# A change to a kernel

A Trainium2 kernel in Tile. Each change is traced through the code before it is run; then its result is given, and at the end why.

## The inputs

From the reference program:

~~~python
D_MODEL = 1024
BATCH = 1
SEQ = 512
DEPTH = 1
DEC_BATCH = 8
DEC_SEQ = 8
PAST_LEN = 4096
PAGE_SIZE = 128
N_HEADS_A = 8
HEAD_DK = 128
HEAD_DV = 128
D_QK = N_HEADS_A * HEAD_DK
D_VA = N_HEADS_A * HEAD_DV
D_CONV = 2 * D_QK + D_VA
CONV_W = 4
DELTA_CHUNK = 64
MLP_CHUNK = 128
N_GROUPS_B = 8
D_B = 1024
GROUP_DIM_B = D_B // N_GROUPS_B
D_FF = ((8 * D_MODEL // 3 + 255) // 256) * 256
SPLIT_POINTS = (D_CONV,
                D_CONV + D_VA,
                D_CONV + D_VA + N_HEADS_A,
                D_CONV + D_VA + 2 * N_HEADS_A,
                D_CONV + D_VA + 2 * N_HEADS_A + 2 * D_B)
D_IN = D_CONV + D_VA + 2 * N_HEADS_A + 2 * D_B + 2 * D_MODEL
kernel_name = "hybrid_gdn_chunkmlp_decoder_step"
_drawn_inputs = setup_inputs
def setup_inputs(seed: int = 0) -> dict:
    key = jax.random.key(seed)
    ks = jax.random.split(key, 24)
    f32 = jnp.float32
    def nrm(k, shape, scale):
        return jax.random.normal(k, shape, f32) * scale
    def gain(k, shape):
        return 1.0 + 0.05 * jax.random.normal(k, shape, f32)
    dt = jax.random.uniform(ks[8], (DEPTH, N_HEADS_A), f32, 0.001, 0.1)
    return {
        "x_prompt": nrm(ks[0], (BATCH, SEQ, D_MODEL), 1.0),
        "x_sample": nrm(ks[1], (DEC_BATCH, DEC_SEQ, D_MODEL), 1.0),
        "state_delta": nrm(ks[2], (DEPTH, DEC_BATCH, N_HEADS_A, HEAD_DK, HEAD_DV), 0.1),
        "state_conv": nrm(ks[3], (DEPTH, DEC_BATCH, CONV_W - 1, D_CONV), 1.0),
        "norm_pre_mix": gain(ks[4], (DEPTH, D_MODEL)),
        "w_in": nrm(ks[5], (DEPTH, D_MODEL, D_IN), D_MODEL ** -0.5),
        "conv_w": nrm(ks[6], (DEPTH, CONV_W, D_CONV), CONV_W ** -0.5),
        "a_log": jnp.log(jax.random.uniform(ks[7], (DEPTH, N_HEADS_A), f32, 1.0, 16.0)),
        "dt_bias": jnp.log(jnp.expm1(dt)),
        "delta_norm_w": gain(ks[9], (DEPTH, HEAD_DV)),
        "sgu_ln_w": gain(ks[10], (DEPTH, D_B)),
        "sgu_ln_b": nrm(ks[11], (DEPTH, D_B), 0.02),
        "w_spatial": nrm(ks[12], (DEPTH, N_GROUPS_B, MLP_CHUNK, MLP_CHUNK), MLP_CHUNK ** -0.5),
        "b_spatial": 1.0 + 0.1 * jax.random.normal(ks[13], (DEPTH, N_GROUPS_B, MLP_CHUNK), f32),
        "w_proj_a": nrm(ks[14], (DEPTH, D_VA, D_MODEL), D_VA ** -0.5),
        "w_proj_b": nrm(ks[15], (DEPTH, D_B, D_MODEL), D_B ** -0.5),
        "w_out": nrm(ks[16], (DEPTH, D_MODEL, D_MODEL), D_MODEL ** -0.5),
        "norm_post_mix": gain(ks[17], (DEPTH, D_MODEL)),
        "norm_pre_ffn": gain(ks[18], (DEPTH, D_MODEL)),
        "w_ffn_in": nrm(ks[19], (DEPTH, D_MODEL, 2 * D_FF), D_MODEL ** -0.5),
        "w_ffn_out": nrm(ks[20], (DEPTH, D_FF, D_MODEL), D_FF ** -0.5),
        "norm_post_ffn": gain(ks[21], (DEPTH, D_MODEL)),
    }
def setup_inputs(seed=0):
    import zlib
    import numpy as np
    out = dict(_drawn_inputs(seed))
    spreads = {}
    factors = {'sgu_ln_b': 2.835}
    for name, (base, spread) in spreads.items():
        noise = np.random.default_rng([zlib.crc32(name.encode()), seed]).standard_normal(out[name].shape)
        drawn = base * np.exp(spread * noise) if base else spread * noise
        out[name] = __import__('jax').numpy.asarray(drawn.astype(out[name].dtype))
    for name, factor in factors.items():
        out[name] = (out[name] * factor).astype(out[name].dtype)
    return out
~~~

## The kernel

This version passes the check below. Parts that the changes do not touch are left out, as marked.

~~~python
from contextlib import ExitStack
import concourse.bass as bass
import concourse.tile as tile
from concourse import mybir
F32 = mybir.dt.float32
F32R = mybir.dt.float32r
BF16 = mybir.dt.bfloat16
AF = mybir.ActivationFunctionType
ALU = mybir.AluOpType
P = 128
D = 1024
KT = 8
NS = 64
NP = 512
T = NS + NP
SPL = NS + 2 * P
HF = (slice(0, SPL), slice(SPL, T))
H = 8
DFF = 2816
FT = DFF // P
NB = 32
EPS = 1e-6
C_Q, C_K, C_V, C_Z, C_AB, C_U, C_VM, C_GA, C_GB = 0, 1024, 2048, 3072, 4096, 4112, 5136, 6160, 7184
CONSTS = ["ident", "ones", "triu", "mneg", "triu_s", "ones_s", "mneg_s", "tril_s", "seqm", "seqm4"]
def _host_consts():
    import numpy as np
    i = np.arange(P)
    s = np.arange(NS)
    same = (s[:, None] // 8) == (s[None, :] // 8)
    up = i[:, None] <= i[None, :]
    ups = same & (s[:, None] <= s[None, :])
    parts = {
        "ident": np.eye(P),
        "ones": np.ones((P, P)),
        "triu": up,
# ... lines 36 to 39 left out
        "tril_s": ups.T,
        "seqm4": (s[:, None] // 8) % 4 == np.arange(4)[None, :],
        "seqm": (s[:, None] // 8) == np.arange(8)[None, :],
    }
    off, cols = {}, 0
# ... lines 45 to 48 left out
    for n in CONSTS:
        o, (r, c) = off[n]
        out[:r, o:o + c] = parts[n]
    return out, off
HOST_CONSTS, CONST_OFF = _host_consts()
def tcol(t):
    return (0, NS) if t == 0 else (NS + P * (t - 1), P)
def build(tc, I, O):
    with ExitStack() as ctx:
        _build(ctx, tc, I, O)
def _build(ctx, tc, I, O):
    nc = tc.nc
    V, S, G, TE = nc.vector, nc.scalar, nc.gpsimd, nc.tensor
    ld = nc.sync.dma_start
    st = nc.gpsimd.dma_start
    x_p, x_s = I["x_prompt"][0], I["x_sample"].rearrange("s t d -> (s t) d")
    w_in = I["w_in"][0]
    def pool(name, bufs, **kw):
        return tc.tile_pool(name=name, bufs=bufs, **kw)
    cst = ctx.enter_context(pool("cst", 1))
    wp = ctx.enter_context(pool("wp", 2))
    xk = ctx.enter_context(pool("xk", 2))
    evp = ctx.enter_context(pool("evp", 6))
    gcx = ExitStack()
    gcp = gcx.enter_context(pool("gcp", 1))
    mm = ctx.enter_context(pool("mm", 3, space=bass.MemoryType.PSUM))
    pg = ctx.enter_context(pool("pg", 5, space=bass.MemoryType.PSUM))
    dr = ctx.enter_context(pool("dr", 1, space=bass.MemoryType.DRAM))
    def mmt():
        return mm.tile([P, 512], F32, name="mmps", tag="mmps")
    def bank():
        return pg.tile([P, 512], F32, name="bank", tag="bank")
    def ev(w=T):
        return evp.tile([P, 603], F32, name="ev", tag="ev")[:, :w]
    def tt(out, a, b, op):
        V.tensor_tensor(out=out, in0=a, in1=b, op=op)
    def stt(out, a, s, b, op0, op1):
        V.scalar_tensor_tensor(out=out, in0=a, scalar=s, in1=b, op0=op0, op1=op1)
    def ts(out, a, s1, op0, s2=None, op1=None):
        if op1 is None:
            V.tensor_scalar(out=out, in0=a, scalar1=s1, scalar2=None, op0=op0)
        else:
            V.tensor_scalar(out=out, in0=a, scalar1=s1, scalar2=s2, op0=op0, op1=op1)
    def act(out, a, f, scale=1.0, accum=None):
        S.activation(out=out, in_=a, func=f, scale=scale, accum_out=accum)
    def rsqrt(out, a, eps, tmp, root=None):
        ts(a, a, eps, ALU.add)
        act(out, a, AF.Sqrt)
        V.reciprocal(out=out, in_=out)
        tt(tmp, out, out, ALU.mult)
        tt(tmp, tmp, a, ALU.mult)
        ts(tmp, tmp, -0.5, ALU.mult, 1.5, ALU.add)
        tt(out, out, tmp, ALU.mult)
        if root is not None:
            tt(root, out, a, ALU.mult)
    ident = cst.tile([P, P], F32, name="ident")
    con = gcp.tile([P, HOST_CONSTS.shape[1] - P], F32, name="con")
    def c(n):
        o, (r, w) = CONST_OFF[n]
        return con[:r, o - P:o - P + w]
    ph0 = ExitStack()
    p0 = ph0.enter_context(pool("p0", 3))
    xt0 = {}
    npm = p0.tile([P, D], F32, name="npm", bufs=1)
    for t in range(5):
        _, n = tcol(t)
        xt0[t] = p0.tile([P, D], F32, name=f"xt{t}", tag="xt", bufs=5)
        ld(out=xt0[t][:n], in_=x_s if t == 0 else x_p[(t - 1) * P:t * P])
        if t == 0:
            st(out=npm, in_=I["norm_pre_mix"][0].partition_broadcast(P))
            S.dma_start(out=ident, in_=I["consts"][:, 0:P])
    st(out=con, in_=I["consts"][:, P:])
    feat = p0.tile([P, P], F32, name="feat", bufs=1)
    st(out=feat[0:96], in_=I["conv_w"][0].rearrange("t (n f) -> (t n) f", f=P))
    st(out=feat[96:97], in_=I["delta_norm_w"])
    fcol = gcp.tile([P, 97], F32, name="fcol")
    def convc(tap, tile_i):
        return fcol[:, tap * 24 + tile_i:tap * 24 + tile_i + 1]
    dnw = fcol[:, 96:97]
    dtb = gcp.tile([P, 2, H], F32, name="dtb")
    st(out=dtb[:, 0], in_=I["dt_bias"][0].partition_broadcast(P))
    st(out=dtb[:, 1], in_=I["a_log"][0].partition_broadcast(P))
    def norm_tile(src, n, junk, sm):
        src = src if isinstance(src, list) else [src]
        w = D // len(src)
        ss = sm.tile([P, 5], F32, name="ss", tag="ss", bufs=4)
        for q, a in enumerate(src):
            act(junk[:n, q * w:(q + 1) * w], a[:n], AF.Square, scale=1.0 / 32.0, accum=ss[:n, 3 * q:3 * q + 1])
        if len(src) == 2:
            tt(ss[:n, 0:1], ss[:n, 0:1], ss[:n, 3:4], ALU.add)
        rsqrt(ss[:n, 1:2], ss[:n, 0:1], EPS, ss[:n, 2:3])
        return ss[:, 1:2]
    def split_fm(src, t, hi, lo):
        o, n = tcol(t)
        for q in range(2):
            ps = bank()
            pv = ps.rearrange("p (a b) -> p a b", b=P)[:, :, :n]
            for j in range(4):
                k = 4 * q + j
                TE.transpose(pv[:, j], src[:n, k * P:(k + 1) * P], ident[:n, :n])
            ks = slice(4 * q, 4 * q + 4)
            S.copy(out=hi[:, ks, o:o + n], in_=pv)
            tt(lo[:, ks, o:o + n], pv, hi[:, ks, o:o + n], ALU.subtract)
    def big(p, nm, tag):
        return p.tile([P, KT, T], F32R, name=nm, tag=tag)
    def fm_tiles(p, nm, tag):
        return big(p, nm + "h", tag), big(p, nm + "l", tag)
    def cols(a):
        return [a[:, k] for k in range(KT)]
    XH_, XL_ = fm_tiles(xk, "x", "xk")
    for t in range(5):
        _, n = tcol(t)
        junk = p0.tile([P, D], F32, name="junk", tag="junk", bufs=1)
        r = norm_tile(xt0[t], n, junk, p0)
        xs = p0.tile([P, D], F32, name="xs", tag="xs", bufs=2)
        stt(xs[:n], xt0[t][:n], r[:n], npm[:n], ALU.mult, ALU.mult)
        split_fm(xs, t, XH_, XL_)
    xh, xl = cols(XH_), cols(XL_)
    ps = bank()
    TE.transpose(ps[:, 0:97], feat[0:97], ident[0:97, 0:97])
    S.copy(out=fcol, in_=ps[:, 0:97])
    ph0.close()
    def wsplit(raw, hi, lo):
        S.copy(out=hi, in_=raw)
        tt(lo, raw, hi, ALU.subtract)
    def wunit(w, col, k0, nk):
        raw = wp.tile([P, KT, P], F32, name="wraw", tag="wraw", bufs=2)
        ld(out=raw[:, :nk], in_=w[k0 * P:(k0 + nk) * P, col:col + P].rearrange("(k p) m -> p k m", p=P))
        hi = wp.tile([P, KT, P], F32R, name="whi", tag="whi")
        lo = wp.tile([P, KT, P], F32R, name="wlo", tag="wlo")
        wsplit(raw[:, :nk], hi[:, :nk], lo[:, :nk])
        return hi, lo
    def fm(w, col, hi, lo, evac, nk=KT):
        def part(ps, hf, wh, wl, k0, n):
            for j in range(n):
                k = k0 + j
                for i, (a, b) in enumerate(((wh, hi), (wh, lo), (wl, hi))):
                    TE.matmul(ps, lhsT=a[:, j, :], rhs=b[k][:, HF[hf]],
                              start=(k == 0 and i == 0), stop=(k == nk - 1 and i == 2))
        full = [mmt(), mmt()]
        pss = [full[0][:, :SPL], full[1][:, :T - SPL]]
        for k0 in range(0, nk, KT):
            n = min(KT, nk - k0)
            wh, wl = wunit(w, col, k0, n)
            for hf in range(2):
                part(pss[hf], hf, wh, wl, k0, n)
                if k0 + n == nk:
                    evac(hf, pss[hf], HF[hf])
    def split(src, hi, lo):
        S.copy(out=hi, in_=src)
        tt(lo, src, hi, ALU.subtract)
    gbd = dr.tile([KT, P, T], F32, name="gbd")
    gad = dr.tile([KT, P, T], F32, name="gad")
    pgd = dr.tile([KT, P, T], F32, name="pgd")
    def gate(col, dst, m):
        sg = ev()
        fm(w_in, col + m * P, xh, xl, lambda hf, ps, sl: act(sg[:, sl], ps, AF.Sigmoid))
        st(out=dst[m], in_=sg)
    NGB = 4
    for m in range(NGB):
        gate(C_GB, gbd, m)
    gm = ExitStack()
    gv = gm.enter_context(pool("gv", 1, side="right"))
    vtm = gv.tile([P, 5, D], F32, name="vtm")
    wst = gv.tile([P, 8, P], F32, name="wst")
    wbt = gv.tile([NS, 8, NS], F32, name="wbt")
    bsp = gv.tile([P, 8, P], F32, name="bsp")
    st(out=bsp.rearrange("p g i -> p (g i)"),
       in_=I["b_spatial"].rearrange("l g i -> l (g i)")[0].partition_broadcast(P))
    ab = gcp.tile([P, 5, 16], F32, name="ab")
    NV = 1040
    CH = ((0, 346), (346, 694), (694, 1040))
    pw = ExitStack()
    wv = pw.enter_context(pool("wv", 1))
    lnw = wv.tile([P, 2, D], F32, name="lnw")
    st(out=lnw[:, 0], in_=I["sgu_ln_w"][0].partition_broadcast(P))
    st(out=lnw[:, 1], in_=I["sgu_ln_b"][0].partition_broadcast(P))
    wvh, wvl = [], []
    for k in range(KT):
        raw = wv.tile([P, NV], F32, name="vraw", tag="vraw", bufs=2)
        ld(out=raw[:, 0:D], in_=w_in[k * P:(k + 1) * P, C_VM:C_VM + D])
        ld(out=raw[:, D:NV], in_=w_in[k * P:(k + 1) * P, C_AB:C_AB + 16])
        hi = wv.tile([P, NV], F32R, name=f"vh{k}")
        lo = wv.tile([P, NV], F32R, name=f"vl{k}")
        wsplit(raw, hi, lo)
        wvh.append(hi)
        wvl.append(lo)
    for t in range(5):
        o, n = tcol(t)
        pa, pc, pb = mmt(), bank(), bank()
        outs = (pa[:, :346], pc[:, :348], pb[:, :346])
        for k in range(KT):
            for i, (a, b) in enumerate(((xh, wvh), (xh, wvl), (xl, wvh))):
                for (c0, c1), ps in zip(CH, outs):
                    TE.matmul(ps, lhsT=a[k][:, o:o + P], rhs=b[k][:, c0:c1],
                              start=(k == 0 and i == 0), stop=(k == KT - 1 and i == 2))
        vt = vtm[:n, t]
        act(vt[:, 0:346], pa[:n, :346], AF.Gelu)
# ... lines 247 to 249 left out
        bs = wv.tile([P, 2, 6], F32, name="bs", tag="bs", bufs=2)
        mv = wv.tile([P, 4], F32, name="mv", tag="mv", bufs=2)
        for q in range(2):
            V.bn_stats(out=bs[:n, q], in_=vt[:, q * 512:(q + 1) * 512])
        V.bn_aggr(out=mv[:n, 0:2], in_=bs[:n])
        rsqrt(mv[:n, 2:3], mv[:n, 1:2], 1e-5, mv[:n, 3:4])
        ts(vt, vt, mv[:n, 0:1], ALU.subtract, mv[:n, 2:3], ALU.mult)
        tt(vt, vt, lnw[:n, 0], ALU.mult)
        tt(vt, vt, lnw[:n, 1], ALU.add)
        if t == 0:
            st(out=O["cv_s"].rearrange("l s t d -> (l s t) d"), in_=vt)
        if t == 4:
            st(out=O["cv_p"][0, 0], in_=vt)
    wsn = wv.tile([P, 8, P], F32, name="wsn")
    st(out=wsn, in_=I["w_spatial"][0].rearrange("g i j -> i g j"))
    wbn = wv.tile([NS, 8, 8], F32, name="wbn")
    for s in range(8):
        st(out=wbn[s * 8:(s + 1) * 8], in_=I["w_spatial"][0, :, 0:8, 0:8].rearrange("g i j -> i g j"))
    wbe = wv.tile([NS, 8, NS], F32, name="wbe")
    for g in range(8):
        tt(wbe[:, g].rearrange("p (s j) -> p s j", j=8), wbn[:, g].unsqueeze(1).broadcast_to([NS, 8, 8]),
           c("tril_s").rearrange("p (s j) -> p s j", j=8), ALU.mult)
    for q in range(2):
        ps = bank()
        for j in range(4):
            TE.transpose(ps[:, j * P:(j + 1) * P], wsn[:, 4 * q + j], ident)
        tt(wst[:, 4 * q:4 * q + 4], ps.rearrange("p (a b) -> p a b", b=P),
           c("triu").unsqueeze(1).broadcast_to([P, 4, P]), ALU.mult)
    ps = bank()
    for g in range(8):
        TE.transpose(ps[:NS, g * NS:(g + 1) * NS], wbe[:, g], ident[:NS, :NS])
    V.tensor_copy(wbt, ps[:NS].rearrange("p (a b) -> p a b", b=NS))
    pw.close()
    okc = ExitStack()
    ok = okc.enter_context(pool("ok", 17))
    def okt(nm, dt=F32):
        return ok.tile([P, T], dt, name=nm, tag="ok")
    gat = gcp.tile([P, 12, 5, H], F32, name="gat")
    X, E1, Z, Z2, GL, BETA, GC, EGN, EKD, SSK, SSQ, SSO = (gat[:, i] for i in range(12))
    gm_s = gcp.tile([NS, 8, H], F32, name="gm_s")
    EGL = gcp.tile([P, 4, H], F32, name="egl")
    EGS = gcp.tile([P, 8, H], F32, name="egs")
    gcd = dr.tile([H, T], F32, name="gcd")
    def gates_a():
        a_, b_ = ab[:, :, 0:H], ab[:, :, H:16]
        def bc5(x):
            return x.unsqueeze(1).broadcast_to([P, 5, H])
        tt(X, a_, bc5(dtb[:, 0]), ALU.add)
        stt(E1, X, -1.0, X, ALU.mult, ALU.max)
        act(E1, E1, AF.Exp, scale=-1.0)
        ts(Z, E1, 2.0, ALU.add)
        V.reciprocal(out=Z, in_=Z)
        tt(Z, Z, E1, ALU.mult)
        tt(Z2, Z, Z, ALU.mult)
        ts(GL, Z2, 1.0 / 17.0, ALU.mult, 1.0 / 15.0, ALU.add)
        for q in (13, 11, 9, 7, 5, 3, 1):
            tt(GL, GL, Z2, ALU.mult)
            ts(GL, GL, 1.0 / q, ALU.add)
        tt(GL, GL, Z, ALU.mult)
        ts(X, X, 0.0, ALU.max)
        stt(GL, GL, 2.0, X, ALU.mult, ALU.add)
        act(dtb[:, 1], dtb[:, 1], AF.Exp)
        stt(GL, GL, -1.0, bc5(dtb[:, 1]), ALU.mult, ALU.mult)
        act(BETA, b_, AF.Exp, scale=-1.0)
        ts(BETA, BETA, 1.0, ALU.add)
        V.reciprocal(out=BETA, in_=BETA)
        G.memset(gat[:, 6:12], 1.0)
        tt(gm_s, GL[:NS, 0].unsqueeze(1).broadcast_to([NS, 8, H]), c("seqm").unsqueeze(2).broadcast_to([NS, 8, H]),
           ALU.mult)
    def gates_b():
        ps = bank()
# ... lines 321 to 338 left out
    def gates_c():
        ps = bank()
        TE.transpose(ps[:40, 0:P], GC.rearrange("p t h -> p (t h)"), ident)
        gcT = ev(P)[:40]
        V.tensor_copy(gcT, ps[:40, 0:P])
        for t in range(5):
            o, n = tcol(t)
            st(out=gcd[:, o:o + n], in_=gcT[t * 8:(t + 1) * 8, :n])
    obh, obl = [], []
    for g in range(8):
        ug = ev()
        fm(w_in, C_U + g * P, xh, xl, lambda hf, ps, sl: act(ug[:, sl], ps, AF.Gelu))
        pm = bank()
        for cc in range(4):
            TE.matmul(pm[:, cc * P:(cc + 1) * P], lhsT=vtm[:, 1 + cc, g * P:(g + 1) * P], rhs=wst[:, g],
                      start=True, stop=True)
        pss = bank()
        TE.matmul(pss[:, :NS], lhsT=vtm[:NS, 0, g * P:(g + 1) * P], rhs=wbt[:, g], start=True, stop=True)
        mx = ev()
        tt(mx[:, NS:].rearrange("p (a b) -> p a b", b=P), pm.rearrange("p (a b) -> p a b", b=P),
           bsp[:, g].unsqueeze(1).broadcast_to([P, 4, P]), ALU.add)
        tt(mx[:, :NS].rearrange("p (a b) -> p a b", b=8), pss[:, :NS].rearrange("p (a b) -> p a b", b=8),
           bsp[:, g, 0:8].unsqueeze(1).broadcast_to([P, 8, 8]), ALU.add)
        tt(mx, mx, ug, ALU.mult)
        hi, lo = okt(f"obh{g}", F32R), okt(f"obl{g}", F32R)
        split(mx, hi, lo)
        obh.append(hi)
        obl.append(lo)
        if g in (1, 3, 5):
            (gates_a, gates_b, gates_c)[g // 2]()
    gm.close()
    for m in range(KT):
        sg = ev()
        if m < NGB:
            ld(out=sg, in_=gbd[m])
        def evac(hf, ps, sl):
            if m < NGB:
                tt(sg[:, sl], ps, sg[:, sl], ALU.mult)
            else:
                S.copy(out=sg[:, sl], in_=ps)
        fm(I["w_proj_b"][0], m * P, obh, obl, evac)
        st(out=pgd[m], in_=sg)
    gd = ExitStack()
    dp = gd.enter_context(pool("dp", 1))
    HG = 4
    def dt_(shape, nm, bufs=1, dt=F32):
        return dp.tile(shape, dt, name=nm, tag=nm, bufs=bufs)
    sct = dt_([P, 24, 27], "sct")
    for q in range(3):
        scn = dt_([24, D], "ae", 1)
        st(out=scn, in_=I["state_conv"][0].rearrange("s r f -> (s r) f")[:, q * D:(q + 1) * D])
        ps = bank()
        for j in range(8):
            TE.transpose(ps[:, j * 24:(j + 1) * 24], scn[:, j * P:(j + 1) * P], ident[:24, :24])
        V.tensor_copy(sct[:, q * 8:(q + 1) * 8, 3:], ps[:, 0:192].rearrange("p (a b) -> p a b", b=24))
    NM = 4 * HG
    XT = dt_([P, NM, P], "XT")
    XS = dt_([NS, HG, NS], "XS")
    XH = dt_([P, NM, NS], "XH")
    ZT = dt_([P, 8 * 136], "ZT")
    PRE = [dt_([P, 611], f"pre{i}") for i in range(2)]
    for z in [XT, XS, XH, ZT] + [p_[:, 0:3] for p_ in PRE]:
        G.memset(z, 0.0)
    oF = [None] * H
    def v4(a):
        return a.rearrange("p (a b) -> p a b", b=P)
    def ck(cc):
        return slice(NS + cc * P, NS + (cc + 1) * P)
    def jk():
        return dt_([P, P], "jk", 2, BF16)
    def qkv(h0, F, part, hh):
        ti = part * 8 + h0 + hh
        pre = PRE[ti % 2]
        sv = pre[:, 515:603].rearrange("p (s e) -> p s e", e=11)
        V.tensor_copy(sv[:, :, 0:3], sct[:, ti, 3:].rearrange("p (s e) -> p s e", e=3))
        def evac(hf, ps, sl):
            if hf == 0:
                S.copy(out=sv[:, :, 3:11], in_=ps[:, :NS].rearrange("p (s e) -> p s e", e=8))
                S.copy(out=pre[:, 3:SPL - NS + 3], in_=ps[:, NS:])
            else:
                S.copy(out=pre[:, SPL - NS + 3:515], in_=ps)
        fm(w_in, ti * P, xh, xl, evac)
        V.tensor_copy(sct[:, ti].rearrange("p (q e) -> p q e", e=3),
                      pre[:, 512:611].rearrange("p (q e) -> p q e", e=11)[:, :, 0:3])
        acc = ev(603)
        act(acc[:, 0:600], pre[:, 0:600], AF.Copy, scale=convc(0, ti))
        for tap in range(1, 4):
            stt(acc[:, 0:600], pre[:, tap:tap + 600], convc(tap, ti), acc[:, 0:600], ALU.mult, ALU.add)
        f = okt(f"f{part}_{h0 + hh}")
        act(f[:, NS:], acc[:, 0:512], AF.Silu)
        act(f[:, :NS].rearrange("p (s e) -> p s e", e=8),
            acc[:, 515:603].rearrange("p (s e) -> p s e", e=11)[:, :, 0:8], AF.Silu)
        F[part, hh] = f
    def conv_state(h0, part):
        ti = part * 8 + h0
        ps = bank()
        for j in range(HG):
            TE.transpose(ps[:27, j * P:(j + 1) * P], sct[:, ti + j], ident)
        csn = ev(512)[:27]
        S.copy(out=csn, in_=ps[:27])
        f0 = ti * P
        st(out=O["sc_p"][0, 0][:, f0:f0 + 512], in_=csn[0:3])
        st(out=O["sc_s"][0].rearrange("s r f -> (s r) f")[:, f0:f0 + 512], in_=csn[3:27])
    class Delta:
        pass
    def delta(h0):
        F = {}
# ... lines 446 to 448 left out
        L = Delta()
        def key_tiles():
            return [lambda hh=hh, p=p: qkv(h0, F, p, hh) for p in (1, 0) for hh in hs]
        def alloc():
            L.Kds = dt_([NS, HG, P], "Kds")
            L.sm = sm = dt_([P, 13, 5, HG], "sm", 1)
            L.smf = sm.rearrange("p a t h -> p a (t h)")
            L.IRK, L.FQ = sm[:, 6], sm[:, 7]
            L.CC, L.SCL, L.TMP, L.TM2 = (sm[:, i] for i in (8, 9, 10, 11))
            L.at = dt_([P, NM, P], "at")
            L.ats = dt_([NS, HG, NS], "rq")
            L.vo = dt_([P, HG, P], "vo")
            L.Vps, L.oS = L.vo[:NS], L.vo[NS:P]
            L.ans = dt_([NS, HG, NS], "ans")
        def decay(hh):
            h = h0 + hh
            gcr = ev()
            st(out=gcr, in_=gcd[h].partition_broadcast(P))
            de = ev()
            stt(de[:NS, :NS], gcr[:NS, :NS], GC[:NS, 0, h:h + 1], c("mneg_s"), ALU.subtract, ALU.min)
            for cc in range(4):
                stt(de[:, ck(cc)], gcr[:, ck(cc)], GC[:, 1 + cc, h:h + 1], c("mneg"), ALU.subtract, ALU.min)
            act(de[:NS, :NS], de[:NS, :NS], AF.Exp)
            act(de[:, NS:], de[:, NS:], AF.Exp)
            return gcr, de
        def state_out(part):
            conv_state(h0, part)
        def prep_k(hh):
# ... lines 477 to 488 left out
        def prep_q(hh):
            h = h0 + hh
            sq = bank()
            TE.matmul(sq[NS:P, 0:P], lhsT=F[0, hh][:, :NS], rhs=ident, start=True, stop=True)
            act(jk()[NS:P], sq[NS:P, 0:P], AF.Square, accum=SSQ[NS:P, 0, h:h + 1])
            tq = bank()
            for cc in range(4):
                TE.transpose(tq[:, cc * P:(cc + 1) * P], F[0, hh][:, ck(cc)], ident)
            for cc in range(4):
                act(jk(), tq[:, cc * P:(cc + 1) * P], AF.Square, accum=SSQ[:, 1 + cc, h:h + 1])
        def norm_qk():
            V.tensor_copy(L.sm[:, 0], sel(SSK))
            V.tensor_copy(L.sm[:, 1], sel(SSQ))
            rsqrt(L.smf[:, 2:4], L.smf[:, 0:2], EPS, L.smf[:, 4:6], L.smf[:, 6:8])
            tt(L.CC, L.sm[:, 2], L.sm[:, 2], ALU.mult)
            tt(L.CC, L.CC, sel(BETA), ALU.mult)
            ts(L.FQ, L.sm[:, 3], P ** -0.5, ALU.mult)
# ... lines 506 to 527 left out
        def invert():
            at, ats = L.at, L.ats
            NE = NM * 4 + 2 * HG
            d1 = dr.tile([NE, NB, NB], F32, name=f"d1_{h0}")
            d2 = dr.tile([2, NE, NB, NB], F32, name=f"d2_{h0}")
# ... lines 533 to 600 left out
        def val_tiles():
            return [lambda hh=hh: val(hh) for hh in hs]
        def val(hh):
            qkv(h0, F, 2, hh)
            ps = bank()
            TE.transpose(ps[:NS, 0:P], F[2, hh][:, :NS], ident)
            ts(L.Vps[:, hh], ps[:NS, 0:P], L.IRK[:NS, 0, hh:hh + 1], ALU.mult)
            tv = bank()
            for cc in range(4):
                TE.transpose(tv[:, cc * P:(cc + 1) * P], F[2, hh][:, ck(cc)], ident)
            Vp[hh] = dt_([P, 4, P], "Vp", HG)
            tt(Vp[hh], v4(tv), L.IRK[:, 1:5, hh:hh + 1].broadcast_to([P, 4, P]), ALU.mult)
            if hh == HG - 1:
                conv_state(h0, 2)
        zv = ZT.rearrange("p (s c) -> p s c", c=136)
        def sample(q):
# ... lines 617 to 639 left out
            for i, hh in enumerate(pr):
                TE.matmul(px[NS:P, i * P:(i + 1) * P], lhsT=L.ans[:, hh], rhs=w2[:, i], start=True, stop=True)
            yield
            tt(oS[:, pr[0]:pr[0] + 2], px[NS:P, 0:256].rearrange("p (a b) -> p a b", b=P), rq[NS:P], ALU.add)
            for i, hh in enumerate(pr):
                h = h0 + hh
                act(jk()[NS:P], oS[:, hh], AF.Square, accum=SSO[NS:P, 0, h:h + 1])
                we = dt_([NS, 4, P], "xe")
                tt(we, w2[:, i].unsqueeze(1).broadcast_to([NS, 4, P]), c("seqm4").unsqueeze(2).broadcast_to([NS, 4, P]),
                   ALU.mult)
                for z in range(2):
                    ps = bank()
                    rows = slice(32 * z, 32 * z + 32)
                    TE.matmul(ps, lhsT=L.Kds[rows, hh], rhs=we[rows].rearrange("p s v -> p (s v)"), start=True, stop=True)
                    for s in range(4):
                        sq = 4 * z + s
                        stt(Si[i][:, sq], Si[i][:, sq], EGS[:, sq, h:h + 1], ps[:, s * P:(s + 1) * P], ALU.mult, ALU.add)
                st(out=O["sd_s"][0, :, h].rearrange("s k v -> k s v"), in_=Si[i])
                yield
        def scan():
            CC = L.CC
            L.oR = oR = dt_([P, HG, 4, P], "at")
            St = {q: dt_([P, 2, P], "St", 2) for q in range(2)}
            for cc in range(4):
                for q in range(2):
# ... lines 665 to 668 left out
                    if cc == 0:
                        for i, hh in enumerate(pr):
                            Rw[i] = Vp[hh][:, 0]
                    else:
                        for i, hh in enumerate(pr):
                            TE.matmul(pA[:, i * P:(i + 1) * P], lhsT=F[1, hh][:, ck(cc)], rhs=S0[:, i],
                                      start=True, stop=True)
                        R = dt_([P, 2, P], "R", 2)
                        for i, hh in enumerate(pr):
                            stt(R[:, i], pA[:, i * P:(i + 1) * P], EGN[:, 1 + cc, h0 + hh:h0 + hh + 1], Vp[hh][:, cc],
                                ALU.mult, ALU.add)
                            Rw[i] = R[:, i]
                    for i, hh in enumerate(pr):
                        TE.matmul(pA[:, 256 + i * P:256 + (i + 1) * P], lhsT=XT[:, hh * 4 + cc], rhs=Rw[i],
                                  start=True, stop=True)
                    w2 = dt_([P, 2, P], "w2", 2)
                    for i, hh in enumerate(pr):
                        act(w2[:, i], pA[:, 256 + i * P:256 + (i + 1) * P], AF.Copy, scale=CC[:, 1 + cc, hh:hh + 1])
                    pB = bank()
                    for i, hh in enumerate(pr):
                        TE.matmul(pB[:, i * P:(i + 1) * P], lhsT=Kd[hh][:, cc], rhs=w2[:, i], start=True, stop=True)
                    pO = pA
                    for i, hh in enumerate(pr):
                        o_ = pO[:, i * P:(i + 1) * P]
                        if cc:
                            TE.matmul(o_, lhsT=F[0, hh][:, ck(cc)], rhs=S0[:, i], start=True, stop=False)
                        TE.matmul(o_, lhsT=an[hh][:, cc * P:(cc + 1) * P], rhs=w2[:, i], start=(cc == 0), stop=True)
                    if cc == 0:
                        V.tensor_copy(S0.rearrange("p a b -> p (a b)"), pB[:, 0:256])
                    else:
                        for i, hh in enumerate(pr):
                            stt(S0[:, i], S0[:, i], EGL[:, cc, h0 + hh:h0 + hh + 1], pB[:, i * P:(i + 1) * P],
                                ALU.mult, ALU.add)
                    for i, hh in enumerate(pr):
                        act(jk(), pO[:, i * P:(i + 1) * P], AF.Square, accum=SSO[:, 1 + cc, h0 + hh:h0 + hh + 1])
                        S.copy(out=oR[:, hh, cc], in_=pO[:, i * P:(i + 1) * P])
                    yield
            for q in range(2):
                st(out=O["sd_p"][0, 0, h0 + 2 * q:h0 + 2 * q + 2].rearrange("h k v -> k h v"), in_=St[q])
        def output():
# ... lines 709 to 711 left out
            ts(TMP, TMP, 1.0 / P, ALU.mult)
            rsqrt(SCL, TMP, EPS, L.TM2)
            tt(SCL, SCL, FQ, ALU.mult)
            yield
            tt(oS, oS, SCL[NS:P, 0].unsqueeze(2).broadcast_to([NS, HG, P]), ALU.mult)
            for hh in hs:
                oF[h0 + hh] = F[0, hh]
            ps = bank()
            for hh in hs:
                TE.transpose(ps[:, hh * NS:(hh + 1) * NS], oS[:, hh], ident[NS:P, NS:P])
            for hh in hs:
                act(oF[h0 + hh][:, :NS], ps[:, hh * NS:(hh + 1) * NS], AF.Copy, scale=dnw)
            yield
            for hh in hs:
                tt(oR[:, hh], oR[:, hh], SCL[:, 1:5, hh:hh + 1].broadcast_to([P, 4, P]), ALU.mult)
                ps = bank()
                for cc in range(4):
                    TE.transpose(ps[:, cc * P:(cc + 1) * P], oR[:, hh, cc], ident)
                act(oF[h0 + hh][:, NS:], ps, AF.Copy, scale=dnw)
                yield
        for n, f in list(locals().items()):
            if callable(f):
                setattr(L, n, f)
        return L
    oah, oal = [None] * H, [None] * H
    def ztile(h):
        sg = ev()
        def evac(hf, ps, sl):
            act(sg[:, sl], ps, AF.Silu)
            tt(sg[:, sl], sg[:, sl], oF[h][:, sl], ALU.mult)
        fm(w_in, C_Z + h * P, xh, xl, evac)
        oah[h], oal[h] = okt(f"oah{h}", F32R), okt(f"oal{h}", F32R)
        split(sg, oah[h], oal[h])
    def gate_b_late(m):
        pbt = ev()
        ld(out=pbt, in_=pgd[m])
        sg = ev()
        def evac(hf, ps, sl):
            act(sg[:, sl], ps, AF.Sigmoid)
            tt(sg[:, sl], sg[:, sl], pbt[:, sl], ALU.mult)
        fm(w_in, C_GB + m * P, xh, xl, evac)
        st(out=pgd[m], in_=sg)
    def weave(gen, tiles, steps):
        n, done = len(tiles), 0
        for i, _ in enumerate(gen):
            while done < n and done * steps < (i + 1) * n:
                tiles[done]()
                done += 1
        for t_ in tiles[done:]:
            t_()
    dA, dB = delta(0), delta(4)
    ga = [lambda m=m: gate(C_GA, gad, m) for m in range(KT)]
    gb = [lambda m=m: gate_b_late(m) for m in range(NGB, KT)]
    zt = [lambda h=h: ztile(h) for h in range(H)]
    def keys(d):
        d.alloc()
        for hh in range(HG):
            d.prep_k(hh)
            d.prep_q(hh)
            yield
        d.norm_qk()
        yield
        d.state_out(1)
        d.state_out(0)
        for hh in range(HG):
            d.gram(hh)
            yield
    def both(d):
        a, b = d.scan(), chain(d.sample(0), d.sample(1))
        for _ in range(10):
            next(a, None)
            yield
            next(b, None)
            yield
    def chain(*gens):
        for g in gens:
            yield from g
    for t_ in dA.key_tiles():
        t_()
# ... lines 791 to 796 left out
    for t_ in zt[4:]:
        t_()
    gd.close()
    mh, ml = map(cols, fm_tiles(xk, "m", "xk"))
    for m in range(KT):
        ga, pb_ = ev(), ev()
        ld(out=ga, in_=gad[m])
        ld(out=pb_, in_=pgd[m])
        def evac(hf, ps, sl):
            tt(ga[:, sl], ps, ga[:, sl], ALU.mult)
            tt(ga[:, sl], ga[:, sl], pb_[:, sl], ALU.add)
            split(ga[:, sl], mh[m][:, sl], ml[m][:, sl])
        fm(I["w_proj_a"][0], m * P, oah, oal, evac)
    okc.close()
    gcx.close()
    hkc = ExitStack()
    hk = hkc.enter_context(pool("hk", 1))
    x1p = ctx.enter_context(pool("x1p", 1, side="right"))
    x1 = x1p.tile([P, 5, D], F32, name="x1")
    wo = ExitStack()
    wop = wo.enter_context(pool("wop", 1, side="right"))
    xrp = wo.enter_context(pool("xrp", 1))
    xrs = [xrp.tile([P, D], F32, name=f"xr{i}") for i in range(2)]
    npx = wop.tile([P, D], F32, name="npx")
    st(out=npx, in_=I["norm_post_mix"][0].partition_broadcast(P))
    woh, wol = [], []
    for k in range(KT):
        raw = wp.tile([P, KT, P], F32, name="wraw", tag="wraw", bufs=2).rearrange("p k m -> p (k m)")
        ld(out=raw, in_=I["w_out"][0, k * P:(k + 1) * P])
        if k < KT - 1:
            hi = wop.tile([P, D], F32R, name=f"oh{k}")
            lo = wop.tile([P, D], F32R, name=f"ol{k}")
        else:
            hi = wp.tile([P, KT, P], F32R, name="whi", tag="whi").rearrange("p k m -> p (k m)")
            lo = wp.tile([P, KT, P], F32R, name="wlo", tag="wlo").rearrange("p k m -> p (k m)")
        wsplit(raw, hi, lo)
        woh.append(hi)
        wol.append(lo)
    npf = wop.tile([P, D], F32, name="npf")
    st(out=npf, in_=I["norm_pre_ffn"][0].partition_broadcast(P))
    HH_, HL_ = big(hk, "hh", "hh"), big(hk, "hl", "hl")
    def wo_mm(t):
        o, n = tcol(t)
        ps = (mmt(), bank())
        for k in range(KT):
            for i, (a, b) in enumerate(((mh, woh), (mh, wol), (ml, woh))):
                for q in range(2):
                    TE.matmul(ps[q], lhsT=a[k][:, o:o + P], rhs=b[k][:, q * 512:(q + 1) * 512],
                              start=(k == 0 and i == 0), stop=(k == KT - 1 and i == 2))
        return ps
    def wo_norm(t, ps):
        o, n = tcol(t)
        xt = xrs[t % 2]
        ld(out=xt[:n], in_=x_s if t == 0 else x_p[(t - 1) * P:t * P])
        r = norm_tile(list(ps), n, x1[:, t], wop)
        for q in range(2):
            qs = slice(q * 512, (q + 1) * 512)
            stt(x1[:n, t, qs], ps[q][:n], r[:n], npx[:n, qs], ALU.mult, ALU.mult)
        tt(x1[:n, t], x1[:n, t], xt[:n], ALU.add)
        r = norm_tile(x1[:, t], n, xt, wop)
        stt(xt[:n], x1[:n, t], r[:n], npf[:n], ALU.mult, ALU.mult)
        split_fm(xt, t, HH_, HL_)
    prev = wo_mm(0)
    for t in range(5):
        cur = wo_mm(t + 1) if t < 4 else None
        wo_norm(t, prev)
        prev = cur
    wo.close()
    hh_, hl_ = cols(HH_), cols(HL_)
    fp = ctx.enter_context(pool("fp", 2, side="right"))
    ah = cols(big(xk, "ah0", "xk")) + cols(big(xk, "ah1", "xk"))
    ah += [fp.tile([P, T], F32R, name=f"ah{k}", bufs=1) for k in range(16, FT)]
    al = [fp.tile([P, T], F32R, name=f"al{k}", bufs=1) for k in range(FT)]
    wfi = I["w_ffn_in"][0]
    for m in range(FT):
        sg = ev()
        fm(wfi, m * P, hh_, hl_, lambda hf, ps, sl: act(sg[:, sl], ps, AF.Silu))
        def evac(hf, ps, sl):
            tt(sg[:, sl], ps, sg[:, sl], ALU.mult)
            split(sg[:, sl], ah[m][:, sl], al[m][:, sl])
        fm(wfi, DFF + m * P, hh_, hl_, evac)
    hkc.close()
    gt = ctx.enter_context(pool("gt", 2))
    ytm = gt.tile([P, 5, D], F32, name="ytm", bufs=1)
    nfx = gt.tile([P, D], F32, name="nfx", bufs=1)
    st(out=nfx, in_=I["norm_post_ffn"][0].partition_broadcast(P))
    ssy = gt.tile([P, 5, 8], F32, name="ssy", bufs=1)
    G.memset(ssy, 1.0)
    for m in range(KT):
        yf = ev()
        fm(I["w_ffn_out"][0], m * P, ah, al, lambda hf, ps, sl: act(yf[:, sl], ps, AF.Copy), nk=FT)
        pt = bank()
        for cc in range(4):
            TE.transpose(pt[:, cc * P:(cc + 1) * P], yf[:, NS + cc * P:NS + (cc + 1) * P], ident)
        for cc in range(4):
            act(ev()[:, :P], pt[:, cc * P:(cc + 1) * P], AF.Square, scale=1.0 / 32.0,
                accum=ssy[:, 1 + cc, m:m + 1])
        ms = slice(m * P, (m + 1) * P)
        tt(ytm[:, 1:5, ms], pt.rearrange("p (a b) -> p a b", b=P), nfx[:, ms].unsqueeze(1).broadcast_to([P, 4, P]),
           ALU.mult)
        pt = bank()
        TE.transpose(pt[:NS, 0:P], yf[:, :NS], ident)
        act(ev()[:NS, :P], pt[:NS, 0:P], AF.Square, scale=1.0 / 32.0, accum=ssy[:NS, 0, m:m + 1])
        tt(ytm[:NS, 0, ms], pt[:NS, 0:P], nfx[:NS, ms], ALU.mult)
    ry = gt.tile([P, 5], F32, name="ry", bufs=1)
    rs_ = gt.tile([P, 2, 5], F32, name="rs_", bufs=1)
    V.tensor_reduce(out=rs_[:, 0], in_=ssy, axis=mybir.AxisListType.X, op=ALU.add)
    rsqrt(ry, rs_[:, 0], EPS, rs_[:, 1])
    for t in range(5):
        _, n = tcol(t)
        stt(x1[:n, t], ytm[:n, t], ry[:n, t:t + 1], x1[:n, t], ALU.mult, ALU.add)
        out = O["y_s"].rearrange("s t d -> (s t) d") if t == 0 else O["y_p"][0, (t - 1) * P:t * P]
        ld(out=out, in_=x1[:n, t])
_INS = ["x_prompt", "x_sample", "state_delta", "state_conv", "norm_pre_mix", "w_in", "conv_w", "a_log", "dt_bias",
        "delta_norm_w", "sgu_ln_w", "sgu_ln_b", "w_spatial", "b_spatial", "w_proj_a", "w_proj_b", "w_out",
        "norm_post_mix", "norm_pre_ffn", "w_ffn_in", "w_ffn_out", "norm_post_ffn"]
_OUTS = {"y_p": (1, 512, 1024), "y_s": (8, 8, 1024), "sd_p": (1, 1, 8, 128, 128), "sc_p": (1, 1, 3, 3072),
         "cv_p": (1, 1, 128, 1024), "sd_s": (1, 8, 8, 128, 128), "sc_s": (1, 8, 3, 3072), "cv_s": (1, 8, 8, 1024)}
def kernel(**inputs):
    import numpy as np
    import concourse.bacc as bacc
    from concourse.bass_utils import run_bass_kernel_spmd
    nc = bacc.Bacc("TRN2", target_bir_lowering=False, num_devices=1)
    arrays, I, O = {}, {}, {}
    for name in _INS:
        arrays[name] = np.ascontiguousarray(inputs[name])
    arrays["consts"] = HOST_CONSTS
    for name, a in arrays.items():
        I[name] = nc.dram_tensor(name, a.shape, mybir.dt.from_np(a.dtype), kind="ExternalInput").ap()
    for name, shape in _OUTS.items():
        O[name] = nc.dram_tensor("out_" + name, shape, F32, kind="ExternalOutput").ap()
    with tile.TileContext(nc) as tc:
        build(tc, I, O)
    r = run_bass_kernel_spmd(nc, [arrays], core_ids=[0])
    return tuple(r.results[0]["out_" + n] for n in _OUTS)
TCKW = {"schedule_with_timeline_sim": True}
~~~

## The check

Each version is built for the chip and then run in the instruction-level simulator with its race detector on. The run must end, and the outputs must be finite and agree with the reference within bounds. A version can fail by a data race, a semaphore race, a deadlock, NaN or inf, wrong values, a read of memory that it has not written, or a refusal by the build. The simulator fills memory that was never written with NaN and refuses most reads of bytes that still belong to an earlier tile. Tile gives a tile its slot at its first write; tiles of one tag take their slots in the order in which the code first writes them, while other ready work may be reordered; a deadlock over slots is found when the kernel is built.

## Change 1, to the kernel above

~~~diff
--- before.py
+++ after.py
@@ -171,29 +171,40 @@
     def wsplit(raw, hi, lo):
         S.copy(out=hi, in_=raw)
         tt(lo, raw, hi, ALU.subtract)
-    def wunit(w, col, k0, nk):
+    def wunit(w, col, k0, nk, wq=None):
         raw = wp.tile([P, KT, P], F32, name="wraw", tag="wraw", bufs=2)
         ld(out=raw[:, :nk], in_=w[k0 * P:(k0 + nk) * P, col:col + P].rearrange("(k p) m -> p k m", p=P))
-        hi = wp.tile([P, KT, P], F32R, name="whi", tag="whi")
-        lo = wp.tile([P, KT, P], F32R, name="wlo", tag="wlo")
+        hi = (wq or wp).tile([P, KT, P], F32R, name="whi", tag="whi")
+        lo = (wq or wp).tile([P, KT, P], F32R, name="wlo", tag="wlo")
         wsplit(raw[:, :nk], hi[:, :nk], lo[:, :nk])
         return hi, lo
+    def part(ps, hf, unit, k0, n, nk, hi, lo):
+        wh, wl = unit
+        for j in range(n):
+            k = k0 + j
+            for i, (a, b) in enumerate(((wh, hi), (wh, lo), (wl, hi))):
+                TE.matmul(ps, lhsT=a[:, j, :], rhs=b[k][:, HF[hf]],
+                          start=(k == 0 and i == 0), stop=(k == nk - 1 and i == 2))
+    def half_ps(hf):
+        return mmt()[:, :HF[hf].stop - HF[hf].start]
     def fm(w, col, hi, lo, evac, nk=KT):
-        def part(ps, hf, wh, wl, k0, n):
-            for j in range(n):
-                k = k0 + j
-                for i, (a, b) in enumerate(((wh, hi), (wh, lo), (wl, hi))):
-                    TE.matmul(ps, lhsT=a[:, j, :], rhs=b[k][:, HF[hf]],
-                              start=(k == 0 and i == 0), stop=(k == nk - 1 and i == 2))
-        full = [mmt(), mmt()]
-        pss = [full[0][:, :SPL], full[1][:, :T - SPL]]
+        pss = [half_ps(0), half_ps(1)]
         for k0 in range(0, nk, KT):
             n = min(KT, nk - k0)
-            wh, wl = wunit(w, col, k0, n)
+            unit = wunit(w, col, k0, n)
             for hf in range(2):
-                part(pss[hf], hf, wh, wl, k0, n)
+                part(pss[hf], hf, unit, k0, n, nk, hi, lo)
                 if k0 + n == nk:
                     evac(hf, pss[hf], HF[hf])
+    def fm_group(w, tiles, hi, lo, nk, wq):
+        units = [[(wunit(w, col, k0, min(KT, nk - k0), wq_), k0, min(KT, nk - k0)) for k0 in range(0, nk, KT)]
+                 for (col, _), wq_ in zip(tiles, wq)]
+        for hf in range(2):
+            for (_, evac), us in zip(tiles, units):
+                ps = half_ps(hf)
+                for unit, k0, n in us:
+                    part(ps, hf, unit, k0, n, nk, hi, lo)
+                evac(hf, ps, HF[hf])
     def split(src, hi, lo):
         S.copy(out=hi, in_=src)
         tt(lo, src, hi, ALU.subtract)
@@ -868,45 +879,71 @@
     ah += [fp.tile([P, T], F32R, name=f"ah{k}", bufs=1) for k in range(16, FT)]
     al = [fp.tile([P, T], F32R, name=f"al{k}", bufs=1) for k in range(FT)]
     wfi = I["w_ffn_in"][0]
-    for m in range(FT):
-        sg = ev()
-        fm(wfi, m * P, hh_, hl_, lambda hf, ps, sl: act(sg[:, sl], ps, AF.Silu))
+    def keep(dst):
+        return lambda hf, ps, sl: S.copy(out=dst[:, sl], in_=ps)
+    def up_evac(m, sg):
         def evac(hf, ps, sl):
             tt(sg[:, sl], ps, sg[:, sl], ALU.mult)
             split(sg[:, sl], ah[m][:, sl], al[m][:, sl])
-        fm(wfi, DFF + m * P, hh_, hl_, evac)
+        return evac
+    wxc = ExitStack()
+    wx = wxc.enter_context(pool("wx", 1))
+    sg0, ug0, sg1 = ev(), ev(), ev()
+    fm_group(wfi, [(0, keep(sg0)), (DFF, keep(ug0)), (P, keep(sg1))], hh_, hl_, KT, (None, None, wx))
+    wxc.close()
+    act(sg0, sg0, AF.Silu)
+    tt(sg0, sg0, ug0, ALU.mult)
+    split(sg0, ah[0], al[0])
+    act(sg1, sg1, AF.Silu)
+    fm(wfi, DFF + P, hh_, hl_, up_evac(1, sg1))
+    for m in range(2, FT):
+        sg = ev()
+        fm(wfi, m * P, hh_, hl_, lambda hf, ps, sl: act(sg[:, sl], ps, AF.Silu))
+        fm(wfi, DFF + m * P, hh_, hl_, up_evac(m, sg))
     hkc.close()
     gt = ctx.enter_context(pool("gt", 2))
+    wy = ctx.enter_context(pool("wy", 3))
     ytm = gt.tile([P, 5, D], F32, name="ytm", bufs=1)
     nfx = gt.tile([P, D], F32, name="nfx", bufs=1)
     st(out=nfx, in_=I["norm_post_ffn"][0].partition_broadcast(P))
     ssy = gt.tile([P, 5, 8], F32, name="ssy", bufs=1)
     G.memset(ssy, 1.0)
-    for m in range(KT):
+    HT = ((0, 1, 2), (3, 4))
+    def y_tile(m):
         yf = ev()
-        fm(I["w_ffn_out"][0], m * P, ah, al, lambda hf, ps, sl: act(yf[:, sl], ps, AF.Copy), nk=FT)
-        pt = bank()
-        for cc in range(4):
-            TE.transpose(pt[:, cc * P:(cc + 1) * P], yf[:, NS + cc * P:NS + (cc + 1) * P], ident)
-        for cc in range(4):
-            act(ev()[:, :P], pt[:, cc * P:(cc + 1) * P], AF.Square, scale=1.0 / 32.0,
-                accum=ssy[:, 1 + cc, m:m + 1])
         ms = slice(m * P, (m + 1) * P)
-        tt(ytm[:, 1:5, ms], pt.rearrange("p (a b) -> p a b", b=P), nfx[:, ms].unsqueeze(1).broadcast_to([P, 4, P]),
-           ALU.mult)
-        pt = bank()
-        TE.transpose(pt[:NS, 0:P], yf[:, :NS], ident)
-        act(ev()[:NS, :P], pt[:NS, 0:P], AF.Square, scale=1.0 / 32.0, accum=ssy[:NS, 0, m:m + 1])
-        tt(ytm[:NS, 0, ms], pt[:NS, 0:P], nfx[:NS, ms], ALU.mult)
-    ry = gt.tile([P, 5], F32, name="ry", bufs=1)
-    rs_ = gt.tile([P, 2, 5], F32, name="rs_", bufs=1)
-    V.tensor_reduce(out=rs_[:, 0], in_=ssy, axis=mybir.AxisListType.X, op=ALU.add)
-    rsqrt(ry, rs_[:, 0], EPS, rs_[:, 1])
-    for t in range(5):
-        _, n = tcol(t)
-        stt(x1[:n, t], ytm[:n, t], ry[:n, t:t + 1], x1[:n, t], ALU.mult, ALU.add)
-        out = O["y_s"].rearrange("s t d -> (s t) d") if t == 0 else O["y_p"][0, (t - 1) * P:t * P]
-        ld(out=out, in_=x1[:n, t])
+        def evac(hf, ps, sl):
+            S.copy(out=yf[:, sl], in_=ps)
+            pt = bank()
+            for i, t in enumerate(HT[hf]):
+                o, n = tcol(t)
+                TE.transpose(pt[:n, i * P:(i + 1) * P], yf[:, o:o + n], ident)
+                act(ev()[:n, :P], pt[:n, i * P:(i + 1) * P], AF.Square, scale=1.0 / 32.0, accum=ssy[:n, t, m:m + 1])
+            if hf == 0:
+                tt(ytm[:NS, 0, ms], pt[:NS, 0:P], nfx[:NS, ms], ALU.mult)
+            i = 1 - hf
+            tt(ytm[:, 1 + 2 * hf:3 + 2 * hf, ms], pt[:, i * P:(i + 2) * P].rearrange("p (a b) -> p a b", b=P),
+               nfx[:, ms].unsqueeze(1).broadcast_to([P, 2, P]), ALU.mult)
+            if m == KT - 1:
+                finish(hf)
+        return m * P, evac
+    def finish(hf):
+        t0, n_ = HT[hf][0], len(HT[hf])
+        ry = gt.tile([P, n_], F32, name="ry", bufs=1)
+        rs_ = gt.tile([P, 2, n_], F32, name="rs_", bufs=1)
+        V.tensor_reduce(out=rs_[:, 0], in_=ssy[:, t0:t0 + n_], axis=mybir.AxisListType.X, op=ALU.add)
+        rsqrt(ry, rs_[:, 0], EPS, rs_[:, 1])
+        for i, t in enumerate(HT[hf]):
+            _, n = tcol(t)
+            out = O["y_s"].rearrange("s t d -> (s t) d") if t == 0 else O["y_p"][0, (t - 1) * P:t * P]
+            for q in range(2):
+                qs = slice(q * 512, (q + 1) * 512)
+                stt(x1[:n, t, qs], ytm[:n, t, qs], ry[:n, i:i + 1], x1[:n, t, qs], ALU.mult, ALU.add)
+                ld(out=out[:, qs], in_=x1[:n, t, qs])
+    for m in range(KT - 2):
+        col, evac = y_tile(m)
+        fm(I["w_ffn_out"][0], col, ah, al, evac, nk=FT)
+    fm_group(I["w_ffn_out"][0], [y_tile(KT - 2), y_tile(KT - 1)], ah, al, FT, (wy, wy))
 _INS = ["x_prompt", "x_sample", "state_delta", "state_conv", "norm_pre_mix", "w_in", "conv_w", "a_log", "dt_bias",
         "delta_norm_w", "sgu_ln_w", "sgu_ln_b", "w_spatial", "b_spatial", "w_proj_a", "w_proj_b", "w_out",
         "norm_post_mix", "norm_pre_ffn", "w_ffn_in", "w_ffn_out", "norm_post_ffn"]
~~~

### Trace

1. The diff, hunk by hunk.
   - `wunit` gains `wq`. `whi` and `wlo` come from `(wq or wp)`; `wraw` stays in `wp` with 2 slots.
   - `part` moves out of `fm` with explicit arguments. `half_ps(hf)` takes one `mmps` tile. `fm` uses both.
   - `fm_group` is new. It builds all units of all tiles first, then runs half 0 of every tile, then half 1 of every tile.
   - FFN-in: m=0 gate, m=0 up and m=1 gate run as a group with `(None, None, wx)`, `wx` having 1 buffer. The m=1 up tile follows through `fm`, then m=2..21 as before.
   - FFN-out: `wy` is a new pool with 3 buffers. `y_tile` evacuates per half, `finish(hf)` is new, and m=6 and m=7 run as a group with `(wy, wy)`.

2. `part` and `fm`. For half 0, `HF[0].stop - HF[0].start` is 320; for half 1 it is 576-320 = 256. These are the old `SPL` and `T - SPL`. Start is at k=0, i=0 and stop at k=nk-1, i=2, as before, and both PSUM tiles are still requested in the order half 0, half 1. The group goes to the same evacuations. Nothing changes in value.

3. Does the first group have enough weight slots? `nk` is `KT` = 8, so each tile has one unit. Gate 0 takes `wp` slot 0, up 0 takes `wp` slot 1, and gate 1 takes the only `wx` slot. Three units are live, with three places. `wraw` has 2 slots: the third load waits for the first `wsplit`, which depends on no matmul of this group. It closes.

4. PSUM in that group: six `mmps` tiles over 3 slots. Half 0 takes three; the fourth, half 1 of tile 0, waits for `keep(sg0)` on half 0, which waits only for its own matmuls. `sg0`, `ug0`, `sg1` hold 3 of 6 `ev` slots. The later `fm(wfi, DFF + P, ...)` waits for `wp` slot 0 to be released by half 1 of gate 0, already earlier in the code. No cycle.

5. Values there. `keep` fills columns 0:320 and 320:576 of each. Then Silu on `sg0`, times `ug0`, split into `ah[0]`, `al[0]`. `sg1` gets Silu over all columns before `up_evac(1, sg1)` multiplies. Both halves are written before they are read, and `ah[1]`, `al[1]` are filled by the up evacuation. m=2..21 covers the rest.

6. Space with `wx`, bytes per partition: `cst` 512, `wp` 3 tags × 2 × 4096 = 24576, `xk` 2 × 18432 = 36864, `evp` 6 × 2432 = 14592, `hk` 36864, `x1` 20480, `fp` (6 + 22) × 2304 = 64512. That is 198400. `wx` adds 8192, giving 206592 against about 212,800 (the Trainium skill, on SBUF, puts the usable part near 208 KiB). It fits. `wxc` closes before `hkc`, so the stack order holds.

7. Space with `wy`: 198400 - 36864 = 161536 after `hkc.close()`. `ytm` 20480 gives 182016; `nfx` 4096 gives 186112; `ssy` 160, `ry` 32 and `rs_` 32 give 186336. `wy` is 2 tags × 3 × 4096 = 24576, giving 210912. The remaining margin is about 1,900 bytes. The printed sum fits.

8. `y_tile` evacuation, half 0. `yf[:, 0:320]` is copied, then tiles 0, 1, 2 are transposed: o=0, n=64 into `pt[:64, 0:128]`; o=64 and o=192, n=128, into columns 128:256 and 256:384. `i = 1` selects columns 128:384 for `ytm[:, 1:3]`. Half 1: o=320 and o=448 into columns 0:256; `i = 0`, `ytm[:, 3:5]`. Indices and shapes agree. Each transpose input lies in the half just copied. PSUM access by ScalarE and VectorE is legal, and all three engines' accesses to `pt` are tracked within one tile.

9. `finish(hf)`. For half 0 it reduces `ssy[:, 0:3]` over 8 columns, and `ssy` was set to 1.0, so rows 64 and up of tile 0 are defined. Is every m in `ssy` by then? `finish` is called from the last tile's evacuation, and in the group tile 6's half-0 evacuation precedes it. `ry` and `rs_` have one slot, and the second call waits for the first call's readers, which need nothing from the second. The `qs` halves cover 0:1024. This part is sound if it is reached.

10. Now the weight slots of the last group. `nk=FT` = 22, so `range(0, 22, 8)` gives k0 = 0, 8, 16 with n = 8, 8, 6: three units per tile. For m=6: U0, U1, U2; for m=7: U3, U4, U5. `zip(tiles, wq)` gives `wq_ = wy` to both tiles, so all six `whi` tiles come from one pool under one tag. That pool has 3 slots for `whi` and 3 for `wlo`. `wp`'s own `whi` slots are not used, because `wq or wp` takes `wy`.

11. First three trips: U0, U1, U2 take slots 0, 1, 2. Fourth: `S.copy(out=hi, in_=raw)` for U3 needs one of those slots back. Who are the last readers? `for hf in range(2)` around `for unit, k0, n in us` reads U0, U1 and U2 at half 0 and again at half 1. So no slot is free until m=6's half-1 matmuls have run on it.

12. Could the scheduler run m=6 half 1 before m=7 half 0, so that U0 is released? The `mmps` tiles are requested in this order: A (m=6, half 0), B (m=7, half 0), C (m=6, half 1), D (m=7, half 1). Tiles of one tag are first written in the order of the code, so C's first write comes after B's. B's first write is `TE.matmul` with U3's `wh` at j=0, k=0. U3 waits for U0's slot; U0 waits for the matmuls into C; C waits for B; B waits for U3. The ring is closed, and a third free `mmps` slot does not help, since it is the order that binds.

13. Does U3 avoid this through another slot? U1 and U2 are likewise read by half 1 into C, after U0. `wlo` has the same count. The group needs more than three places and has three; the count does not depend on timing.

14. Left out are, among others, parts of `_host_consts`, `gates_b`, `prep_k`, `gram`, `invert`, `sample`, `scan` and `output`. None of them can release a `wy` slot, as `wy` is created after them.

15. Weighing. The first group, the index arithmetic and `finish` close. Space has a thin margin of about 1,900 bytes, a lesser risk of a refusal. The last group builds six weight units, each read in both halves, in a pool of three, which is a cycle on every schedule. The forecast is a deadlock over slots, found when the kernel is built.

Verdict before the run: it deadlocks (chance of passing: 3 in 100).

### Result

The version deadlocked.

~~~text
DeadlockException: Deadlock detected!
Tile wraw_12035 (needed by I-12036, InstDMACopy from kernel.py::176) is waiting for a slot of tag 'wraw' (without tag= or offset=, a tile's tag is its name) of pool 'wp' (bufs=2); all of that tag's slots are held by wraw_12023, wraw_12029.
Tile whi_12025 (needed by I-12027, InstTensorCopy from kernel.py::172) is waiting for a slot of tag 'whi' (without tag= or offset=, a tile's tag is its name) of pool 'wy' (bufs=3); all of that tag's slots are held by whi_12007, whi_12013, whi_12019.
If the tiles on a line above must be live at the same time, raise bufs= for their tag or give some of them another tag.
  line 965, in kernel: with tile.TileContext(nc) as tc:
~~~

## Trying a fix

Steps 10 to 13 found it: whi_12007, whi_12013 and whi_12019 hold wy while whi_12025, the fourth unit, waits. Both wraw slots back up behind it. A fourth wy slot overruns space; only the last tile is grouped.

~~~diff
--- before.py
+++ after.py
@@ -941,8 +941,8 @@
                 stt(x1[:n, t, qs], ytm[:n, t, qs], ry[:n, i:i + 1], x1[:n, t, qs], ALU.mult, ALU.add)
                 ld(out=out[:, qs], in_=x1[:n, t, qs])
-    for m in range(KT - 2):
+    for m in range(KT - 1):
         col, evac = y_tile(m)
         fm(I["w_ffn_out"][0], col, ah, al, evac, nk=FT)
-    fm_group(I["w_ffn_out"][0], [y_tile(KT - 2), y_tile(KT - 1)], ah, al, FT, (wy, wy))
+    fm_group(I["w_ffn_out"][0], [y_tile(KT - 1)], ah, al, FT, (wy,))
 _INS = ["x_prompt", "x_sample", "state_delta", "state_conv", "norm_pre_mix", "w_in", "conv_w", "a_log", "dt_bias",
         "delta_norm_w", "sgu_ln_w", "sgu_ln_b", "w_spatial", "b_spatial", "w_proj_a", "w_proj_b", "w_out",
~~~

The group now holds three units in three wy slots, and m=6 streams its units through wp as the earlier tiles do. The last tile still runs half 0 through finish(0) before half 1, and all eight ssy columns are filled by then. Space stays at 210912 of about 212,800 bytes. The per-half transposes and finish have not yet run, so a fault hidden there, or the thin space margin, is the remaining risk. Chance of passing: 88 in 100.

The patched version passed the check.

The run confirms that three units in three `wy` slots leave no ring, and that the per-half evacuation, `finish` and the space total pass together; none of these was tested alone, and the patched version was not run on a chip. The patch cures the fault. It gives up grouping m=6 with m=7: m=6's half 1 now stands before `finish(0)`. The first group needs no mending: its three tiles have one unit each, and two `wp` slots and one `wx` slot hold them.

## Why change 1 failed

The rule that decides the case is in the check's statement: tiles of one tag are first written in code order, so a free `mmps` slot cannot let a later half overtake. Before the change, `fm` took both PSUM tiles first and ran both halves on each unit. A unit's last reader thus never waited for a later unit, and two slots per tag were enough.

On a chip. The build stops while the instructions are being ordered, so no program exists and nothing reaches a chip.

The trace in hindsight. Steps 10 to 12 decided it, and they hold: step 10 counts six units against three slots, step 11 finds that half 1 reads the first three again, and step 12 closes the ring through the order of the `mmps` tiles. The sums in steps 6 and 7 recount to 206592 and 210912 bytes, the second leaving about 1,900 below about 212,800. The doubt over space in step 15 is settled by the patched version, which keeps `wx`, `wy` and `gt` and builds. The first group, closed in steps 3 to 5, is unchanged in that version. The deciding steps did not rest on left-out lines.

To carry over. When a change builds all weight units of one or more tiles before looping over halves, count the units that the second half reads again, per pool and tag, with the real number of units per tile, and compare with `bufs`. Then check whether the first-write order of the PSUM tag allows any slot to be released earlier.
